# A change to a kernel

A Trainium2 kernel in raw Bass. Each change is traced through the code before it is run; then its result is given, and at the end why.

## The inputs

From the reference program:

~~~python
D_MODEL = 2048
BATCH = 1
SEQ = 128
DEPTH = 2
DEC_BATCH = 1
DEC_SEQ = 512
PAST_LEN = 128
GRID_W = 64
EPS = 1e-6
CHUNK = 64
Q_BLOCK = 128
H_A = 4
DK_A = 128
DV_A = 128
W_A = H_A * DV_A
CONV_K = 5
H_B = 8
Q_LORA = 512
KV_LORA = 256
NOPE_DIM = 128
ROPE_DIM = 64
AXIS_ROPE = ROPE_DIM // 2
DV_B = 128
W_B = H_B * DV_B
ROPE_THETA = 10000.0
SM_SCALE = (NOPE_DIM + ROPE_DIM) ** -0.5
H_C = 4
DK_C = 128
DV_C = 128
W_C = H_C * DV_C
MIX_W = W_A + W_B + W_C
SPLIT_SIZES = (H_A * DK_A, H_A * DK_A, W_A, W_A, 2 * H_A, 2 * H_A,
               Q_LORA, KV_LORA, ROPE_DIM, W_B,
               H_C * DK_C, H_C * DK_C, W_C, W_C, W_C, 2 * H_C, 2 * H_C)
N_IN = sum(SPLIT_SIZES)
kernel_name = 'hybrid_gdn_mla_mlstm_diffusion_step'
~~~

The reference program's inputs, by name, type and shape:

~~~text
x_prompt: float32 [1, 128, 2048]
x_sample: float32 [1, 512, 2048]
cache_mla_ckv: float32 [1, 2, 128, 256]
cache_mla_krope: float32 [1, 2, 128, 64]
state_gdn: float32 [1, 2, 2, 4, 128, 128]
state_mlstm_c: float32 [1, 2, 2, 4, 128, 128]
state_mlstm_n: float32 [1, 2, 2, 4, 128]
state_mlstm_m: float32 [1, 2, 2, 4]
c: float32 [1, 2048]
c_ctx: float32 [2048]
w_ada: float32 [2, 2048, 6144]
b_ada: float32 [2, 6144]
g_pre: float32 [2, 2048]
g_post: float32 [2, 2048]
w_in: float32 [2, 2048, 6496]
gdn_conv: float32 [2, 5, 1536]
gdn_a_log: float32 [2, 2, 4]
gdn_dt_bias: float32 [2, 2, 4]
gdn_norm: float32 [2, 128]
mla_q_norm: float32 [2, 512]
mla_kv_norm: float32 [2, 256]
mla_w_uq: float32 [2, 512, 1536]
mla_w_ukv: float32 [2, 256, 2048]
mlstm_b_i: float32 [2, 2, 4]
mlstm_b_f: float32 [2, 2, 4]
mlstm_norm: float32 [2, 128]
w_out: float32 [2, 2048, 2048]
~~~

## The kernel

This version passes the check below. Parts that the changes do not touch are left out, as marked.

~~~python
import itertools
import math
from contextlib import ExitStack
import numpy as np
import concourse.bass as bass
from concourse import mybir
F32 = mybir.dt.float32
F32R = mybir.dt.float32r
F16 = mybir.dt.float16
ACT = mybir.ActivationFunctionType
ALU = mybir.AluOpType
AX = mybir.AxisListType.X
# ... lines 13 to 17 left out
HALF = TOK // 2
KT = D_MODEL // P
H_A, H_B, H_C = 4, 8, 4
# ... lines 21 to 49 left out
HEADS_OF_VALUES = 4
STREAM = dict(gates=0, gdn=8 * H_A, mlstm=10 * H_C, mla_in=30, mla=H_B + H_B // 2 + H_B // HEADS_OF_VALUES, out=2 * KT)
STREAM_HALVES = sum(STREAM.values())
CELLS = 8
PIECE = 2
PARTS = 2 * CELLS // PIECE
RAW_SLOTS = 2
# ... lines 57 to 106 left out
C_ID, C_ONE, C_NEG, C_FOLD, C_ROPE = 0, 128, 256, 512, 640
# ... lines 108 to 126 left out
class Body:
# ... lines 128 to 133 left out
    def did(self, ins, label=None):
        ins.then_inc(self.stage.sems[self.me], 1)
        self.n += 1
        if label:
            self.stage.book[self.me][label] = self.n
        return ins
    def link(self, ins, label=None):
        self.did(ins, label)
        self.eng.wait_ge(self.stage.sems[self.me], self.value(self.me, self.n))
    def wait(self, who, label):
        n = self.stage.book[who].get(label, 1)
        if self.seen.get(who, 0) < n:
            self.seen[who] = n
            self.eng.wait_ge(self.stage.sems[who], self.value(who, n))
    def note(self):
        self.stage.book[self.me][""] = self.n
    def leave(self):
        self.note()
        self.eng.sem_inc(self.stage.passed, 1)
    def end(self):
# ... lines 154 to 157 left out
        self.eng.sem_inc(self.stage.passed, 1)
def build(nc, io, book):
    ctx = ExitStack()
    with ctx:
# ... lines 162 to 165 left out
        def sem(name):
            return ctx.enter_context(nc.semaphore(name))
        def stage(name, engines="pe act dve"):
            return Stage(name, {e: sem(f"{name}_{e}_steps") for e in engines.split()}, sem(f"{name}_passed"), book)
# ... lines 170 to 172 left out
        raw = sb("raw", [P, RAW_SLOTS, CELLS, P])
# ... lines 174 to 176 left out
        w_hi = sb("w_hi", [P, 2, CELLS, P], F32R)
        w_lo = sb("w_lo", [P, 2, CELLS, P], F32R)
# ... lines 179 to 194 left out
        cst = sb("small_constants", [P, 3])
        pj = [ps(f"projection{i}", [P, 2, 512]) for i in range(2)]
        wa = ps("wa", [P, 1024])
# ... lines 198 to 201 left out
        ones = con[:, C_ONE:C_ONE + P]
# ... lines 203 to 213 left out
        def wt(i):
            return W[:, i, :]
# ... lines 216 to 267 left out
        def ada_bank(c):
            return wa[:, (c % 2) * WIDE:(c % 2 + 1) * WIDE]
        def ada_turned(c):
            return wb[:, 2 * WIDE_CELLS * c:2 * WIDE_CELLS * (c + 1)]
        wide_sum = [wb[:, j * WIDE:(j + 1) * WIDE] for j in range(2)]
        def wide_columns(u):
# ... lines 274 to 279 stand in the diff
        MLA_ORDER = [1, 2, 3, 4, 0]
        MLA_SCORES = [pj[i][:, :, :].rearrange("p a n -> p (a n)") for i in range(2)]
        wa_halves, wb_halves = (x[:, :].rearrange("p (a n) -> p a n", a=2) for x in (wa, wb))
        work_flat = W[:, :, :].rearrange("p a n -> p (a n)")
        def part(at, n):
            return work_flat[:, at:at + n]
# ... lines 286 to 293 left out
        def value_bank(t):
            return ((wa_halves, wa_halves, pj[1], pj[1], wb_halves, wb_halves)[t])[:, t % 2, :]
        def head_and_tile(i):
            return i // TILES, MLA_ORDER[i % TILES]
        def value_half(g):
            return MLA_HALVES.index(("values", g))
        def plain_half(h):
            return MLA_HALVES.index(("plain", h))
        def rope_half(pair):
            return MLA_HALVES.index(("rope", pair))
        def cells_used(n):
            at = n % STREAM_HALVES - (MLA_IN_AT + STREAM["mla_in"])
            kind = MLA_HALVES[at][0] if 0 <= at < len(MLA_HALVES) else "all"
            return {"plain": PLAIN_CELLS, "rope": ROPE_CELLS}.get(kind, CELLS)
        def latent_split(l):
            return l * STREAM_HALVES + STREAM["gates"] + STREAM["gdn"] + STREAM["mlstm"] + 31
        raw_full = [sem(f"raw_full{s}") for s in range(RAW_SLOTS)]
        raw_free = [sem(f"raw_free{s}") for s in range(RAW_SLOTS)]
        ada_full = [sem(f"ada_full{s}") for s in range(QUADS)]
        ada_free = [sem(f"ada_free{s}") for s in range(QUADS)]
        wide_full = [sem(f"wide_full{s}") for s in range(WIDE_SLOTS)]
        wide_free = [sem(f"wide_free{s}") for s in range(WIDE_SLOTS)]
        wide_room = sem("wide_room")
        wide_step = sem("wide_step")
        wide_copied = sem("wide_copied")
        wide_turned = sem("wide_turned")
        wide_added = sem("wide_added")
        split_done = sem("split_done")
        split_part = sem("split_part")
        split_used = sem("split_used")
        cond_in = sem("cond_in")
        const_in = sem("const_in")
        levels_in = sem("levels_in")
        gates_in = sem("gate_weights_in")
        x_in = [sem(f"x_in{i}") for i in range(X_CHUNKS)]
        params_in = sem("params_in")
        x_ahead = sem("x_ahead")
        x_late = sem("x_late")
        rows_out = sem("rows_out")
        m0_in = sem("m0_in")
        m_out = sem("m_out_stored")
        rows_in = [sem(f"rows_in{d}") for d in range(2)]
        state_in = [sem(f"state_in{d}") for d in range(2)]
        state_out = [sem(f"state_out{d}") for d in range(2)]
        crows_in = [sem(f"mlstm_rows_in{d}") for d in range(2)]
        cstate_in = [sem(f"mlstm_state_in{d}") for d in range(2)]
# ... lines 340 to 345 stand in the diff
        s_sq = [stage("squares0", "pe act"), stage("squares1", "pe act")]
        s_norm = [stage(f"norm{l}", "pe act dve") for l in range(DEPTH)]
        s_gate = stage("gates")
        s_gdn = stage("gdn")
        s_mli = stage("mlstm_in", "pe act")
# ... lines 351 to 358 left out
        def _(sp):
# ... lines 360 to 362 left out
            def stream(n):
                if n >= RAW_SLOTS:
                    sp.wait_ge(raw_free[n % RAW_SLOTS], n // RAW_SLOTS)
                used = cells_used(n)
                sp.dma_start(raw[:, n % RAW_SLOTS, 0:used, :].rearrange("p c n -> p (c n)"),
                             io["w_stream"][n // STREAM_HALVES, n % STREAM_HALVES, :, 0:used * P])\
                    .then_inc(raw_full[n % RAW_SLOTS], 16)
            for c in range(NORM_STEPS):
# ... lines 371 to 374 left out
                if c < RAW_SLOTS:
                    stream(c)
            sp.dma_start(lvl[:, :, :, :], io["levels"]).then_inc(levels_in, 16)
            for n in range(RAW_SLOTS, DEPTH * STREAM_HALVES):
# ... lines 379 to 386 left out
        @block.gpsimd
        def _(pool):
            pool.sem_inc(split_used, 2)
            for l in range(0, DEPTH):
                for n in range(l * STREAM_HALVES, (l + 1) * STREAM_HALVES):
                    s = n % RAW_SLOTS
# ... lines 393 to 403 stand in the diff
                    pool.wait_ge(split_part, n * PARTS + 2 * used // PIECE)
                    if used < CELLS:
                        pool.sem_inc(split_part, PARTS - 2 * used // PIECE)
                    pool.sem_inc(raw_free[s], 1)
                    pool.sem_inc(split_done, 1)
                B = s_res.body("pool", pool, l)
                B.wait("act", "rstd copied")
                pool.wait_ge(x_ahead, (l + 1) * X_AHEAD * 16)
                for k in POOL_TILES:
# ... lines 413 to 415 left out
                    B.did(nc.gpsimd.tensor_tensor(xo[:, k, :], xo[:, k, :], x_tile(k), ALU.add), f"added{k}")
                B.leave()
        @block.tensor
        def _(pe):
            mm = nc.tensor.matmul
            def parts_ready(n):
                pe.wait_ge(split_done, n + 1)
            def project(out, n, second=None):
                last = None
                for half in range(2):
# ... lines 426 to 428 left out
                    for c in range(CELLS):
                        k = half * CELLS + c
                        tile = (k + CELLS) % KT if second else k
                        for a in range(2):
                            hs = slice(a * HALF, (a + 1) * HALF)
                            o = out[:, a, 0:HALF]
                            mm(o, w_hi[:, half, c, :], h_hi[:, tile, hs], start=(k == 0), stop=False)
                            mm(o, w_hi[:, half, c, :], h_lo[:, tile, hs], start=False, stop=False)
                            last = mm(o, w_lo[:, half, c, :], h_hi[:, tile, hs], start=False, stop=(k == KT - 1))
                        if c == TURN_CELL and n + half in TURN_AT:
                            wide_turn(TURN_AT[n + half])
                    if half == 0:
                        last.then_inc(split_used, 1)
                return last
            def used_and(B, last, n, label):
                last.then_inc(split_used, 1)
                pe.wait_ge(split_used, n + 2)
                B.did(pe.nop(), label)
            def wide_turn(u):
                if u in HEAD_UNITS[1::2]:
                    pe.wait_ge(s_mls.sems["dve"], (HEAD_UNITS.index(u) + 1) // 2 * H_C * s_mls.total["dve"])
                pe.wait_ge(wide_copied, 2 * (u + 1 + sum(v <= u for v in HEAD_UNITS)))
                if u:
                    pe.wait_ge(wide_added, u)
                for c in range(WIDE_CELLS):
                    for j in range(2):
                        last = mm(wide_columns(u)[:, 2 * c + j:2 * c + j + 1], wide_rows[:, j, c * P:(c + 1) * P],
                                  ones[:, 0:1], start=True, stop=True)
                last.then_inc(wide_turned, 1)
            class Ahead:
                def __init__(self, B, n, tiles):
                    self.B, self.n, self.tiles, self.at = B, n, tiles, 0
                def cells(self, count):
                    for _ in range(count):
                        j, k = divmod(self.at, KT)
# ... lines 464 to 467 left out
                        half, c = divmod(k, CELLS)
                        if c == 0:
                            parts_ready(self.n + (2 * j + half))
                        for a in range(2):
                            hs, o = slice(a * HALF, (a + 1) * HALF), pj[j % 2][:, a, 0:HALF]
                            mm(o, w_hi[:, half, c, :], h_hi[:, k, hs], start=(k == 0), stop=False)
                            mm(o, w_hi[:, half, c, :], h_lo[:, k, hs], start=False, stop=False)
                            last = mm(o, w_lo[:, half, c, :], h_hi[:, k, hs], start=False, stop=(k == KT - 1))
                        if c == CELLS - 1:
                            last.then_inc(split_used, 1)
# ... lines 478 to 480 left out
            def each_tile(out, lhs, rhs):
                last = None
                for t in range(TILES):
                    last = mm(T(out, t), T(lhs, t), T(rhs, t), start=True, stop=True)
                return last
            def each_block(out, lhs, rhs):
                last = None
                for t in range(TILES):
                    for g in range(2):
                        rows_ = slice(2 * g * BLOCK, 2 * (g + 1) * BLOCK)
                        last = mm(out[rows_, t * BLOCK:(t + 1) * BLOCK], T(lhs, t)[:, rows_], rhs(t), start=True, stop=True)
# ... lines 492 to 497 left out
            def column_sums(out, src, first=True, last=True):
                mm(out[:, 0:512], ones, src[:, 0:512], start=first, stop=last)
                return mm(out[:, 512:TOK], ones, src[:, 512:TOK], start=first, stop=last)
            def halved_sums(out, src):
                mm(out[:, 0, 0:HALF], ones, src[:, 0:HALF], start=True, stop=True)
                return mm(out[:, 1, 0:HALF], ones, src[:, HALF:TOK], start=True, stop=True)
            for l in range(0, DEPTH):
                N = s_norm[l].body("pe", pe, None)
                layer0 = int(l * STREAM_HALVES)
                A = s_ada.body("pe", pe, 0)
                def quad(c, q):
                    pe.wait_ge(ada_full[q], (c + 1) * 16)
                    for g in range(ROW_GROUPS):
                        last = mm(ada_bank(c)[g * COND_W:(g + 1) * COND_W, :], cond[:, q * ROW_GROUPS + g, :],
                                  ada_slot(q)[:, g * WIDE:(g + 1) * WIDE], start=(q == 0), stop=(q == QUADS - 1))
                    last.then_inc(ada_free[q], 1)
                def turned(c):
                    A.wait("dve", f"rows{c}")
                    for i in range(WIDE_CELLS):
                        last = mm(ada_turned(c)[:, 2 * i:2 * i + 2], wide_rows[:, c % 2, i * P:(i + 1) * P], select,
                                  start=True, stop=True)
                    A.did(last, f"turned{c}")
                def gate_cells(ks):
                    N.wait("act", f"u{ks[-1]}")
                    for a in range(2):
                        hs = slice(a * HALF, (a + 1) * HALF)
                        for k in ks:
                            g = k % ROW_GROUPS
                            last = mm(pj[1][g * GATE_W:(g + 1) * GATE_W, a, 0:HALF], gate_weights[:, k * GATE_W:(k + 1) * GATE_W],
                                      u_tile(k)[:, hs], start=(k < ROW_GROUPS), stop=(k >= KT - ROW_GROUPS))
                    N.did(last, f"gate cells{ks[-1]}")
                def q_cell(k):
# ... lines 530 to 538 left out
                    if c == CELLS - 1:
                        last.then_inc(split_used, 1)
                if l == 0:
# ... lines 542 to 572 left out
                    pe.sem_inc(wide_room, 1)
# ... lines 574 to 579 left out
                N.wait("act", "gates copied")
# ... lines 581 to 585 left out
                for j in range(1, 4):
                    if j > 1:
                        B.wait("act", f"ahead taken{j - 2}")
                    project(pj[j % 2], layer0 + STREAM["gates"] + 2 * j).then_inc(split_used, 1)
# ... lines 590 to 600 left out
                for h in range(0, H_A):
# ... lines 602 to 604 left out
                    B.wait("act", "q squared")
                    B.did(column_sums(wa, wt(9)), "q sum")
                    ahead.cells(1)
                    B.wait("act", "k squared")
# ... lines 609 to 691 left out
                    B.wait("act", "o squared")
# ... lines 693 to 696 left out
                n0_ = int(l * STREAM_HALVES + (STREAM["gates"] + STREAM["gdn"] + 8))
# ... lines 698 to 749 left out
                n0_ = int(l * STREAM_HALVES + (STREAM["gates"] + STREAM["gdn"] + STREAM["mlstm"]))
                first_unit = 0 if l == 0 else GATE_UNITS + NORM_UNITS
                for j in range(5, 15):
# ... lines 753 to 756 left out
                    project(pj[j % 2], n0_ + 2 * j).then_inc(split_used, 1)
# ... lines 758 to 773 left out
                n0_ = int(l * STREAM_HALVES + (STREAM["gates"] + STREAM["gdn"] + STREAM["mlstm"] + STREAM["mla_in"]))
# ... lines 775 to 781 left out
                def some_values(g, tiles):
                    n = n0_ + value_half(g)
                    parts_ready(n)
                    for t in tiles:
                        for k in range(KV_TILES):
                            at = k * KEYS + t * P
                            cs = slice(k * HEADS_OF_VALUES, (k + 1) * HEADS_OF_VALUES)
# ... lines 789 to 791 left out
                        if t == VALUE_TILES[-1]:
                            last.then_inc(split_used, 1)
# ... lines 794 to 804 left out
                def query_product(n, cell, out, ks):
                    parts_ready(n)
                    for k in ks:
                        for a in range(2):
                            hs = slice(a * HALF, (a + 1) * HALF)
                            last = three(out[:, a, 0:HALF], w_hi[:, n % 2, cell + k, :], w_lo[:, n % 2, cell + k, :],
                                         cqn[k][0][:, hs], cqn[k][1][:, hs], k == 0, k == Q_TILES - 1)
                    if ks[-1] == Q_TILES - 1:
                        last.then_inc(split_used, 1)
                def plain_queries(h, ks):
                    query_product(n0_ + plain_half(h), KV_TILES, wb_halves, ks)
                def rope_queries(pair, out, ks):
                    query_product(n0_ + rope_half(pair), 0, out, ks)
                def scores(i):
# ... lines 819 to 830 left out
                    for a, b, o in spans:
                        mm(MLA_SCORES[i % 2][:, o:o + b - a], T(qn, t), kn[:, a:b], start=True, stop=False)
                        last = mm(MLA_SCORES[i % 2][:, o:o + b - a], T(qp, t), k_pe[:, a:b], start=False, stop=True)
# ... lines 834 to 845 left out
                def output(i):
# ... lines 847 to 851 left out
                    vs = slice((h % HEADS_OF_VALUES) * P, (h % HEADS_OF_VALUES + 1) * P)
                    for j in range(nk):
                        last = mm(wa[:, 768:768 + P], values4[:, k0 + j, vs], T(probs_t[i % 2], j),
# ... lines 855 to 892 left out
                key_product(0, pj[0])
# ... lines 894 to 924 left out
                    pe.wait_ge(s_spl.sems["dve"], (l + 1) * s_spl.total["dve"])
                for f in range(0, KT // 2):
                    B = s_out.body("pe", pe, l * (KT // 2) + f)
                    n0_ = int(l * STREAM_HALVES + f * 4 + (STREAM_HALVES - STREAM["out"]))
                    project(pj[0], n0_, rest_split).then_inc(split_used, 1)
                    B.wait("dve", "begun")
# ... lines 931 to 940 stand in the diff
                    for k in range(KT):
                        Q.wait("act", f"square{k}")
                        for a in range(2):
                            last = mm(pj[1][:, a, 0:HALF], ones, x_tile(k)[:, a * HALF:(a + 1) * HALF],
                                      start=(k == 0), stop=(k == KT - 1))
                    Q.did(last, "sum")
                    Q.leave()
        @block.scalar
        def _(act):
            A = nc.scalar.activation
            act.preload_act_table_set("natural_log_exp_and_others")
            for i in range(X_CHUNKS):
                ks = slice(i * KT // X_CHUNKS, (i + 1) * KT // X_CHUNKS)
                act.dma_start(xo[:, ks, :], io["x"][:, ks, :]).then_inc(x_in[i], 16)
            def sigmoid(B, out, src, label):
                B.link(A(out, src, ACT.Exp, scale=-1.0))
                B.link(A(out, out, ACT.Ln, bias=1.0))
                B.did(A(out, out, ACT.Exp, scale=-1.0), label)
# ... lines 959 to 964 stand in the diff
            act.wait_ge(cond_in, 16)
            B = s_init.body("act", act, None)
            B.wait("dve", "eps")
            B.link(A(cond[:, :, 0:2], cond_t[:, :, :], ACT.Exp, scale=-1.0), "cond exp")
            B.end()
            for l in range(0, DEPTH):
# ... lines 971 to 973 left out
                if l == 0:
                    Q = s_sq[0].body("act", act, None)
                    for k in range(KT):
                        act.wait_ge(x_in[k * X_CHUNKS // KT], 16)
                        if k >= SQUARE_SLOTS:
                            Q.wait("pe", f"square used{k - SQUARE_SLOTS}")
                        Q.did(A(u_tile(k), xo[:, k, :], ACT.Square), f"square{k}")
                    Q.wait("pe", f"square used{KT - 1}")
                    rsqrt(Q, halves(wt(5)), pj[1][:, :, 0:HALF], halves(wt(4)), 1.0 / D_MODEL, "rstd")
                    Q.leave()
                N = s_norm[l].body("act", act, None)
                def high(k):
                    N.wait("act", f"u{k}")
                    N.did(A(h_hi[:, k, :], u_tile(k), ACT.Copy), f"hi{k}")
                def gate_group(k):
                    return k | 1 if l == 0 else k | 3
                for k in range(KT):
                    N.wait("dve", f"mul{k // NORM_KS if l == 0 else k // CELLS}")
# ... lines 992 to 1006 left out
                N.did(A(halves(wt(4)), pj[1][:, :, 0:HALF], ACT.Copy), "gates copied")
                N.end()
                B = s_gate.body("act", act, l)
                g = PRM["gates"]
# ... lines 1011 to 1013 left out
                def gate(at):
                    return wb_halves[at:at + 8, :, 0:HALF]
                B.did(A(halves(W[0:8, 0, :]), gate(0), ACT.Identity, bias=prm[0:8, g + 1:g + 2]))
                B.did(A(halves(W[0:8, 1, :]), gate(96), ACT.Identity, bias=prm[0:8, g + 3:g + 4]))
                B.did(A(halves(W[0:8, 15, :]), gate(64), ACT.Identity, bias=prm[0:8, g + 2:g + 3]), "i")
                B.link(A(halves(W[0:8, 14, :]), gate(32), ACT.Exp, scale=-1.0), "beta exp")
                B.link(A(W[0:8, 1, :], W[0:8, 1, :], ACT.Copy, scale=-1.0), "x")
                B.link(A(W[0:8, 2:4, :], xx, ACT.Abs))
                B.link(A(W[0:8, 2:4, :], W[0:8, 2:4, :], ACT.Exp, scale=-1.0))
# ... lines 1023 to 1029 stand in the diff
                B.link(A(W[0:8, 8:10, :], W[0:8, 8:10, :], ACT.Exp, scale=-1.0), "em exp")
                for d in range(2):
                    hs = slice(4 * d, 4 * d + 4)
                    act.dma_start(rows[0, hs, :], W[hs, 10 + 2 * d, :]).then_inc(rows_out, 16)
                    act.dma_start(rows[1, hs, :], W[hs, 14, :]).then_inc(rows_out, 16)
                    act.dma_start(rows[2, hs, :], W[hs, 2 + d, :]).then_inc(rows_out, 16)
                    act.dma_start(rows[3, hs, :], W[hs, 6 + d, :]).then_inc(rows_out, 16)
                    act.dma_start(io["new_m"][l, d, :, :], mout[hs, d:d + 1]).then_inc(rows_out, 16)
                take(B, n0_, 2, xt(6))
                take(B, n0_, 3, xt(7))
                B.wait("pe", "columns6")
                B.link(A(tokc[:, :, :, :].rearrange("p k t h -> p (k t h)"), wb[:, 0:7 * TILES * 8], ACT.Copy))
# ... lines 1042 to 1044 left out
                for h in range(0, H_A):
                    B = s_gdn.body("act", act, l * H_A + h)
                    now = int((l * H_A + h + 1) * 16)
                    n0_ = int(l * STREAM_HALVES + h * 8 + (STREAM["gates"] + 8))
                    B.wait("dve", "zeros")
                    for i in range(3):
                        B.did(A(pads[i][:, 2:2 + CTX], xt(4 + i)[:, 0:CTX], ACT.Copy))
                        B.did(A(pads[i][:, 6 + CTX:6 + TOK], xt(4 + i)[:, CTX:TOK], ACT.Copy), f"{'qkv'[i]} padded")
# ... lines 1053 to 1062 left out
                    B.did(A(wt(9), wt(0), ACT.Square), "q squared")
                    B.wait("dve", "k silu")
                    B.did(A(wt(11), wt(1), ACT.Square), "k squared")
                    for tile, kind in ((row_g[1], 0), (row_beta[1], 1)):
                        act.dma_start(tile, rows[kind, bass.ds(h + 4, 1), :].partition_broadcast(P)).then_inc(rows_in[1], 16)
                    B.wait("pe", "k sum")
# ... lines 1069 to 1071 left out
                    B.wait("pe", "q sum")
                    rsqrt(B, wt(10), wa[:, 0:TOK], wt(10), 1.0, "q rstd", DK_SCALE)
                    B.wait("act", "v padded")
                    take(B, n0_, 0, xt(4))
                    B.wait("pe", "k turned")
                    B.did(A(wt(2), wb[:, 0:TOK], ACT.Copy))
                    B.wait("pe", "v turned")
                    B.did(A(wt(3), wa[:, 0:TOK], ACT.Copy), "v turned taken")
# ... lines 1080 to 1084 left out
                    take(B, n0_, 1, xt(5))
                    def by_columns(out, src, column, label):
                        for t in range(TILES):
                            B.did(A(T(out, t), T(src, t), ACT.Copy, scale=colt[:, column, t:t + 1]), label)
# ... lines 1089 to 1092 left out
                    for v in range(SQUARE + 1, LEVELS):
                        for d in range(2):
                            B.wait("pe", f"ld{d}{v}")
                            B.did(A(PROD[d], (wa, wb)[d][:, 0:TOK], ACT.Copy), f"ld taken{d}{v}")
                        if v < LEVELS - 1:
                            take(B, n0_, 2, xt(6))
# ... lines 1099 to 1102 left out
                    for n in range(TILES):
                        for d in range(2):
                            B.wait("pe", f"vnew{d}{n}")
                            B.did(A(T(VNEW[d], visits(d)[n]), (wa, wb)[d][:, 0:P], ACT.Copy), f"vnew taken{d}{n}")
# ... lines 1107 to 1110 left out
                    take(B, n0_, 3, xt(7))
                    B.wait("dve", "o whole")
                    B.did(A(wt(6), wt(4), ACT.Square), "o squared")
                    B.wait("pe", "o sum")
# ... lines 1115 to 1121 left out
                B.did(A(halves(xt(8)), pj[0][:, :, 0:HALF], ACT.Copy))
                B.end()
                for h in range(0, H_C):
                    B = s_mls.body("act", act, l * H_C + h)
                    n0_ = int(l * STREAM_HALVES + h * 10 + (STREAM["gates"] + STREAM["gdn"] + 10))
# ... lines 1127 to 1133 left out
                    B.did(A(wt(0), xt(4), ACT.Copy, scale=DK_SCALE), "q taken")
                    B.wait("pe", "k turned")
                    B.did(A(wt(3), wa[:, 0:TOK], ACT.Copy), "k turned taken")
# ... lines 1137 to 1141 left out
                    take(B, n0_, 0, xt(4))
# ... lines 1143 to 1145 left out
                    take(B, n0_, 1, xt(5))
# ... lines 1147 to 1151 left out
                    take(B, n0_, 2, xt(6))
                    B.wait("dve", "oz ready")
                    take(B, n0_, 3, xt(7))
                    B.wait("dve", "h whole")
                    for t in range(TILES):
                        B.did(A(T(wt(4), t), T(wt(12), t), ACT.Square, accum_out=mxs[:, 0, t:t + 1]), "h squared")
                    B.wait("act", "h squared")
                    rsqrt(B, mxs[:, 2, :], mxs[:, 0, :], mxs[:, 1, :], 1.0 / P, "h rstd")
                    for t in range(TILES):
                        B.did(A(T(wt(4), t), T(wt(12), t), ACT.Copy, scale=mxs[:, 2, t:t + 1]), "h scaled")
                    take(B, n0_, 4, xt(8))
# ... lines 1163 to 1172 left out
                def squared(k, src, label):
                    B.did(A(wt(14 + 2 * (k % 2)), src, ACT.Square), label)
                for k in range(2):
                    squared(k, xt(4 + k), f"cq squared{k}")
                for j in range(5):
                    B.did(A(wt(j), xt(4 + j), ACT.Copy), f"taken{j}")
                for k in range(2, Q_TILES):
                    B.wait("dve", "cq added")
                    squared(k, xt(4 + k), f"cq squared{k}")
                n0_ = int(l * STREAM_HALVES + (STREAM["gates"] + STREAM["gdn"] + STREAM["mlstm"]))
                for j in range(5, 15):
                    if j == 14:
                        B.wait("pe", "key pe")
                        act.wait_ge(wide_added, GATE_UNITS if l == 0 else len(UNITS))
                        B.link(A(kp[:, 0:TOK], wa[:, 0:TOK], ACT.Copy), "key pe taken")
                        B.wait("dve", "ckv normed")
                        act.dma_start(io["new_ckv"][l, :, :, :], W[:, 4:6, 0:CTX]).then_inc(latent_out, 16)
                        act.wait_ge(split_used, latent_split(l))
                        for k in range(KV_TILES):
                            at = k * KEYS
                            B.did(A(h_hi[:, 4:7, :].rearrange("p a n -> p (a n)")[:, at:at + TOK], wt(4 + k), ACT.Copy),
                                  f"latent hi{Q_TILES + k}")
                        for k in range(Q_TILES):
                            B.did(A(h_hi[:, k, :], wt(k), ACT.Copy), f"latent hi{k}")
                        B.wait("act", f"latent hi{Q_TILES - 1}")
                    act.wait_ge(split_used, n0_ + 2 * j + 4)
                    if j < 7:
                        B.link(A(halves(wt(j)), pj[j % 2][:, :, 0:HALF], ACT.Copy), f"taken{j}")
                    else:
# ... lines 1202 to 1204 left out
                        B.link(A(halves(x), pj[j % 2][:, :, 0:HALF], ACT.Copy), f"taken{j}")
                        sigmoid(B, e, x, f"zb sigmoid{j}")
                    if j == 5:
                        B.wait("dve", "cq squares")
                        for k in range(KV_TILES):
                            squared(k, wt(4 + k), f"ckv squared{k}")
                    if j == 6:
                        act.dma_start(io["new_kr"][l, :, :], W[0:64, 6, 0:CTX]).then_inc(latent_out, 16)
                        B.wait("pe", "cq sum")
                        B.wait("dve", "ckv squares")
                        rsqrt(B, wt(14), wa[:, 0:TOK], wt(14), 1.0 / (Q_TILES * P), "cq rstd")
                    if j == 8:
                        B.wait("pe", "ckv sum")
# ... lines 1218 to 1224 left out
                n0_ = int(l * STREAM_HALVES + (STREAM["gates"] + STREAM["gdn"] + STREAM["mlstm"] + STREAM["mla_in"]))
                def take_values(g):
                    for t in VALUE_TILES[0::2]:
                        B.wait("pe", f"values{g}{t}")
                        B.did(A(values4[:, t, :], value_bank(t), ACT.Copy), f"v taken{g}{t}")
                def take_keys(h, src):
                    B.wait("pe", f"keys{h}")
                    B.did(A(halves(k_nope[h % 2]), src[:, :, 0:KEYS // 2], ACT.Copy), f"k nope taken{h}")
                def take_queries(h):
                    act.wait_ge(split_used, n0_ + plain_half(h) + 3)
                    B.did(A(halves(q_nope[h % 2]), wb_halves[:, :, 0:HALF], ACT.Copy), f"q nope taken{h}")
                take_values(0)
                take_keys(0, pj[0])
                take_queries(0)
                for g in range(H_B // HEADS_OF_VALUES):
                    first, end = g * PASSES, (g + 1) * PASSES
                    for i in range(first, end + 1):
# ... lines 1242 to 1249 left out
                        if i - 1 >= first:
# ... lines 1251 to 1254 left out
                            B.did(A(probs_t[(i - 1) % 2][:, 0:nk], wa[:, 0:nk], ACT.Copy), f"turned taken{i - 1}")
# ... lines 1256 to 1265 left out
                for k in range(H_B):
                    B.did(A(h_hi[:, k, :], xo[:, H_A + k, :], ACT.Copy), f"hi{k}")
# ... lines 1268 to 1273 left out
                for f in range(0, KT // 2):
                    B = s_out.body("act", act, l * (KT // 2) + f)
                    n0_ = int(l * STREAM_HALVES + f * 4 + (STREAM_HALVES - STREAM["out"]))
                    for j in range(2):
                        act.wait_ge(split_used, n0_ + 2 * j + 4)
                        B.did(A(halves(wt(j)), pj[j][:, :, 0:HALF], ACT.Square), f"square{j}")
                    B.end()
# ... lines 1281 to 1286 stand in the diff
                    act.dma_start(x_tile(k), came[:, k, :]).then_inc(x_late, 16)
                if l == 0:
                    Q = s_sq[1].body("act", act, None)
                for k in range(KT):
                    B.wait("pool" if k in POOL_TILES else "dve", f"added{k}")
                    if l == 0:
# ... lines 1293 to 1297 left out
                if l == 0:
                    Q.wait("pe", "sum")
                    Q.link(A(halves(wt(5)), pj[1][:, :, 0:HALF], ACT.Ln, bias=cst[:, 0:1], scale=1.0 / D_MODEL))
# ... lines 1301 to 1305 left out
        def _(dve):
            V = nc.vector
            tt, ts, stt = V.tensor_tensor, V.tensor_scalar, V.scalar_tensor_tensor
            def sigmoid_from_exp(B, ap, label=None):
                B.link(ts(ap, ap, 1.0, None, ALU.add))
                B.link(V.reciprocal(ap, ap), label)
            def add_wide(u):
# ... lines 1313 to 1316 left out
                V.tensor_tensor(mod[:, to:to + WIDE_CELLS, :],
                                wide_columns(u).rearrange("p (a b) -> p a b", b=2),
                                bada[:, layer, at:at + WIDE_CELLS].unsqueeze(2).to_broadcast([P, WIDE_CELLS, 2]),
                                ALU.add).then_inc(wide_added, 1)
            class Rider:
# ... lines 1322 to 1328 left out
                def pieces(self, count):
                    for _ in range(count):
                        u, k = divmod(self.at, KT)
                        i, c = divmod(self.at, WIDE_KS)
# ... lines 1333 to 1337 left out
                        for j in range(2):
# ... lines 1339 to 1341 left out
                            else:
                                dve.wait_ge(wide_step, 2 * self.at + j - 1)
                                so_far = wide_rows[:, j, :] if k == HEAD_RIDE and u in HEAD_UNITS else wide_sum[j]
                                stt(wide_sum[j], wide[:, s, c, :], cond[:, k, j:j + 1], so_far,
                                    ALU.mult, ALU.add).then_inc(wide_step, 1)
                        self.at += 1
                        if c == WIDE_KS - 1:
                            dve.wait_ge(wide_step, 2 * self.at)
                            dve.sem_inc(wide_free[s], 1)
# ... lines 1351 to 1356 left out
            B.did(V.memset(cst[:, 0:1], EPS))
            B.did(V.memset(cst[:, 1:2], math.log(DK_SCALE)))
# ... lines 1359 to 1364 left out
            for l in range(0, DEPTH):
                dve.wait_ge(params_in, (l + 1) * 16)
                dve.sem_inc(s_init.passed, 1)
# ... lines 1368 to 1371 left out
                def norm_step(c):
# ... lines 1373 to 1383 left out
                    for n, at in enumerate((ks[0], KT + ks[0])):
                        A.did(tt(mod[:, at:at + NORM_KS, :], both[:, n * NORM_KS:(n + 1) * NORM_KS, :],
                                 bada[:, 0, at:at + NORM_KS].unsqueeze(2).to_broadcast([P, NORM_KS, 2]), ALU.add), f"mod{c}")
# ... lines 1387 to 1390 left out
                def mul_part(at, n, label):
                    ks = slice(at, at + n)
                    N.link(stt(mul[:, ks, :], mod[:, KT + at:KT + at + n, :], 1.0,
                               par("g_pre", KT)[:, ks].unsqueeze(2).to_broadcast([P, n, 2]), ALU.add, ALU.mult),
# ... lines 1395 to 1405 left out
                else:
                    dve.wait_ge(wide_added, GATE_UNITS + NORM_UNITS)
                    for part in range(2):
                        mul_part(part * CELLS, CELLS, part)
# ... lines 1410 to 1597 left out
                for h in range(0, H_C):
# ... lines 1599 to 1633 left out
                    for n in range(TILES):
                        for d in range(2):
# ... lines 1636 to 1658 left out
                            done.add(t)
                    B.did(V.memset(cst[:, 2:3], 0.0), "h whole")
# ... lines 1661 to 1668 left out
                B.link(tt(wt(8), wt(14), wt(16), ALU.add), "cq added")
                for k in range(2, Q_TILES):
                    B.wait("act", f"cq squared{k}")
                    B.link(tt(wt(8), wt(8), wt(14 + 2 * (k % 2)), ALU.add), "cq squares")
# ... lines 1673 to 1675 left out
                B.link(tt(wt(7), wt(14), wt(16), ALU.add), "ckv squares")
# ... lines 1677 to 1696 left out
                dve.wait_ge(split_used, latent_split(l))
                dve.wait_ge(cache_in, (l + 1) * 32)
                for k in range(KV_TILES):
                    s = slice(k * KEYS + TOK, (k + 1) * KEYS)
# ... lines 1701 to 1703 left out
                for k in range(KV_TILES):
                    s = slice(k * KEYS, k * KEYS + TOK)
# ... lines 1706 to 1714 left out
                n0_ = int(l * STREAM_HALVES + (STREAM["gates"] + STREAM["gdn"] + STREAM["mlstm"] + STREAM["mla_in"]))
                def take_values(g):
                    for t in VALUE_TILES[1::2]:
                        if t == VALUE_TILES[-1]:
                            dve.wait_ge(split_used, n0_ + value_half(g) + 3)
# ... lines 1720 to 1722 left out
                def rope(h, src):
                    dve.wait_ge(split_used, n0_ + rope_half(h // 2) + 3)
                    own = slice(64 * (h % 2), 64 * (h % 2) + 64)
                    for ps_ in (slice(0, 64), slice(64, P)):
                        B.did(tt(halves(q_pe[h % 2][ps_, :]), src[own, :, 0:HALF], halves(con[ps_, C_ROPE:C_ROPE + TOK]),
# ... lines 1728 to 1776 left out
                for f in range(0, KT // 2):
                    B = s_out.body("dve", dve, l * (KT // 2) + f)
                    B.did(V.memset(cst[:, 2:3], 0.0), "begun")
                    if l == 0 and f and 2 * f - 1 < OUT_RIDES:
                        rider.pieces(OUT_RIDE)
                    for j in range(2):
                        B.wait("act", f"square{j}")
                        k = 2 * f + j
# ... lines 1785 to 1791 stand in the diff
                if l == 0:
                    add_wide(GATE_UNITS + NORM_UNITS - 1)
                B = s_res.body("dve", dve, l)
                B.did(V.memset(cst[:, 2:3], 0.0), "y squared")
                B.wait("act", "rstd")
                dve.wait_ge(x_ahead, (l + 1) * X_AHEAD * 16)
                own = [k for k in range(KT) if k not in POOL_TILES]
                part = (MLA_SCORES[0][:, 0:TOK], wb[:, 0:TOK])
                for i in range(0, len(own), 2):
                    for j, k in enumerate(own[i:i + 2]):
                        if i:
                            B.wait("dve", f"added{own[i - 2 + j]}")
                        B.did(tt(part[j], xo[:, k, :], wa[:, 0:TOK], ALU.mult), f"part{k}")
                    for j, k in enumerate(own[i:i + 2]):
# ... lines 1806 to 1808 left out
                        B.did(tt(xo[:, k, :], part[j], x_tile(k), ALU.add), f"added{k}")
                B.end()
def column_tiles(w, picks):
# ... lines 1812 to 1814 left out
    w = w.reshape(depth, rows_ // (CELLS * P), CELLS, P, len(picks), P)
    return w.transpose(0, 4, 1, 3, 2, 5).reshape(depth, -1, P, CELLS * P)
# ... lines 1817 to 1820 left out
def filled(w):
    fill = np.zeros(w.shape[:2] + (CELLS * P - w.shape[2],), w.dtype)
# ... lines 1823 to 1855 left out
def kernel(x_prompt, x_sample, cache_mla_ckv, cache_mla_krope, state_gdn, state_mlstm_c,
# ... lines 1857 to 1869 left out
    gates = np.concatenate([first + np.arange(8) for first in (ga, ba, ic, fc)])
# ... lines 1871 to 1902 left out
    put("gates", np.stack([a.reshape(L, 8) for a in (gdn_a_log, gdn_dt_bias, mlstm_b_i, mlstm_b_f)], axis=2))
    arrays = {
# ... lines 1905 to 1910 left out
        "w_gates": w_in[:, :, gates].reshape(L, KT, P, GATE_W).transpose(0, 2, 1, 3).reshape(L, P, KT * GATE_W),
# ... lines 1912 to 1938 left out
~~~

## The check

Each version is built for the chip and then run in the instruction-level simulator with its race detector on. The run must end, and the outputs must be finite and agree with the reference within bounds. A version can fail by a data race, a semaphore race, a deadlock, NaN or inf, wrong values, a read of memory that it has not written, or a refusal by the build. The simulator fills memory that was never written with NaN and refuses most reads of bytes that still belong to an earlier tile.

## Change 1, to the kernel above

~~~diff
--- before.py
+++ after.py
@@ -274,6 +274,10 @@
             return wa[:, 1008 + (u % 2) * 2 * WIDE_CELLS:1008 + (u % 2 + 1) * 2 * WIDE_CELLS]
         X_TILES = [2, 3, 6, 7, 9, 10, 11, 12, 13, 14, 15, 16, 0, 1, 8, 4]
         X_AHEAD = 12
+        HIGH_BY_ACT = (STREAM["gates"] + 4, STREAM["gates"] + 5)
+        def high_parts_at(n):
+            l, m = divmod(n, STREAM_HALVES)
+            return (l * len(HIGH_BY_ACT) + HIGH_BY_ACT.index(m)) * (CELLS // PIECE)
         POOL_TILES = (1, 4, 6, 9, 12, 14)
         def x_tile(k):
             return wt(X_TILES[k])
@@ -340,6 +344,7 @@
         cstate_out = [sem(f"mlstm_state_out{d}") for d in range(2)]
         cache_in = sem("cache_in")
         latent_out = sem("latent_out")
+        high_part = sem("high_part")
         y_out = sem("y_out")
         s_init = stage("init", "act dve")
         s_ada = stage("ada", "pe dve")
@@ -393,11 +398,16 @@
                     pool.wait_ge(split_used, n + 1)
                     pool.wait_ge(raw_full[s], (n // RAW_SLOTS + 1) * 16)
                     used = cells_used(n)
-                    for c in range(0, used, PIECE):
+                    by_act = n - l * STREAM_HALVES in HIGH_BY_ACT
+                    if by_act:
+                        pool.sem_inc(split_part, CELLS // PIECE)
+                    for c in range(0, 0 if by_act else used, PIECE):
                         cs = slice(c, c + PIECE)
                         nc.gpsimd.tensor_scalar(w_hi[:, s, cs, :], raw[:, s, cs, :], 1.0, None, ALU.mult).then_inc(split_part, 1)
                     for c in range(0, used, PIECE):
                         cs = slice(c, c + PIECE)
+                        if by_act:
+                            pool.wait_ge(high_part, high_parts_at(n) + c // PIECE + 1)
                         pool.wait_ge(split_part, n * PARTS + c // PIECE + 1)
                         nc.gpsimd.tensor_tensor(w_lo[:, s, cs, :], raw[:, s, cs, :],
                                                 w_hi[:, s, cs, :].bitcast(F32), ALU.subtract).then_inc(split_part, 1)
@@ -931,10 +941,16 @@
                     project(pj[1], n0_ + 2, rest_split).then_inc(split_used, 1)
                     B.did(pe.nop())
                     B.wait("dve", "taken0")
+                    if f == KT // 2 - 1:
+                        B.wait("dve", "added0")
+                        for a in range(2):
+                            mm(pj[0][:, a, 0:HALF], ones, wt(8)[:, a * HALF:(a + 1) * HALF], start=True, stop=False)
+                        B.wait("act", "square1")
                     B.leave()
                 B = s_res.body("pe", pe, l)
-                B.wait("dve", "y squared")
-                B.did(halved_sums(pj[0], wt(8)), "sum")
+                for a in range(2):
+                    last = mm(pj[0][:, a, 0:HALF], ones, wt(1)[:, a * HALF:(a + 1) * HALF], start=False, stop=True)
+                B.did(last, "sum")
                 B.leave()
                 if l == 0:
                     Q = s_sq[1].body("pe", pe, None)
@@ -959,6 +975,14 @@
             def take(B, n, j, dst):
                 act.wait_ge(split_used, n + (2 * j + 4))
                 B.did(A(halves(dst), pj[j % 2][:, :, 0:HALF], ACT.Copy), f"ahead taken{j}")
+            def high_parts(n):
+                s = n % RAW_SLOTS
+                act.wait_ge(raw_full[s], (n // RAW_SLOTS + 1) * 16)
+                act.wait_ge(split_used, n + 1)
+                act.wait_ge(split_done, n)
+                for c in range(0, CELLS, PIECE):
+                    cs = slice(c, c + PIECE)
+                    A(w_hi[:, s, cs, :], raw[:, s, cs, :], ACT.Copy).then_inc(high_part, 1)
             def rsqrt(B, out, src, tmp, scale, label, post=1.0):
                 B.link(A(tmp, src, ACT.Ln, bias=cst[:, 0:1], scale=scale))
                 B.link(A(out, tmp, ACT.Exp, scale=-0.5, bias=(cst[:, 1:2] if post != 1.0 else 0.0)), label)
@@ -1023,7 +1047,9 @@
                 B.link(A(W[0:8, 2:4, :], W[0:8, 2:4, :], ACT.Ln, bias=1.0), "log")
                 n0_ = int(l * STREAM_HALVES + STREAM["gates"])
                 take(B, n0_, 0, xt(4))
+                high_parts(n0_ + HIGH_BY_ACT[0] - STREAM["gates"])
                 take(B, n0_, 1, xt(5))
+                high_parts(n0_ + HIGH_BY_ACT[1] - STREAM["gates"])
                 B.wait("dve", "wi")
                 B.link(A(W[0:8, 6:8, :], W[0:8, 6:8, :], ACT.Exp), "wi exp")
                 B.wait("dve", "em")
@@ -1281,6 +1307,7 @@
                 B = s_res.body("act", act, l)
                 B.wait("pe", "sum")
                 B.link(A(halves(wt(4)), pj[0][:, :, 0:HALF], ACT.Ln, bias=cst[:, 0:1], scale=1.0 / D_MODEL))
+                B.wait("dve", "y squared")
                 B.did(A(wa[:, 0:TOK], wt(4), ACT.Exp, scale=-0.5), "rstd")
                 B.link(A(wt(5), wt(4), ACT.Exp, scale=-0.5), "rstd copied")
                 for k in range(X_AHEAD, KT):
@@ -1785,7 +1812,10 @@
                         for a, b, n, at in ((0, CTX, 0, 0), (CTX, HALF, 0, 1), (HALF, TOK, 1, 1)):
                             B.did(ts(xo[:, k, a:b], pj[j][:, n, a - n * HALF:b - n * HALF], mul[:, k, at:at + 1], None,
                                      ALU.mult), f"taken{j}")
-                        B.link(tt(wt(8), wt(8), wt(j), ALU.add))
+                        if f < KT // 2 - 1 or j == 0:
+                            B.link(tt(wt(8), wt(8), wt(j), ALU.add), f"added{j}")
+                        else:
+                            B.did(V.memset(cst[:, 2:3], 0.0), f"added{j}")
                         if l == 0 and j == 0 and 2 * f < OUT_RIDES:
                             rider.pieces(OUT_RIDE)
                     B.end()
~~~

### Trace

1. The diff, hunk by hunk.
- H1 defines `HIGH_BY_ACT` = (4, 5) and `high_parts_at`. H2 adds the semaphore `high_part`.
- H3: for halves 4 and 5 of a layer, gpsimd skips its `w_hi` writes, adds 4 to `split_part` and waits on `high_part` before each `w_lo` piece.
- H4: PE begins the closing column sum inside `s_out` at f=7 (pj[0], both banks, from `wt(8)`), then finishes it in `s_res` from `wt(1)`. The PE wait on "y squared" goes.
- H5 and H6: ACT gains `high_parts(n)`, called after take 0 and after take 1 in the gates stage.
- H7: ACT waits for "y squared" before writing `wa`.
- H8: DVE's last add (f=7, j=1) becomes a memset, and the step is labelled "added{j}".

2. Numbers. `STREAM_HALVES` = 0+32+40+30+14+32 = 148, which is even, so half parity equals slot in both layers. PARTS = 8 and CELLS // PIECE = 4. The halves are n=4,5 and n=152,153. `high_parts_at` gives 0, 4, 8, 12. ACT passes `n0_ + 4 - 0` with `n0_ = l*148`, the same n. It makes four increments per call, so waits 1..4, 5..8, 9..12 and 13..16 match the pieces in order.

3. `split_part` on gpsimd. At n=4 the previous half ended with a wait for 32, so `sem_inc(split_part, 4)` gives exactly 36. The waits are 33, 34, 35, 36, already met. Four `w_lo` increments reach 40 = 4*8+8, the closing wait. At n=5, 40 goes to 44, then 48. Half 6 starts at 48 in the usual way. Could these waits now be met by the wrong increment? They carry no data ordering here, since `high_part` does, and gpsimd's own `sem_inc` has already met them. Closed.

4. Does ACT overwrite a `w_hi` slot still in use? Half 4 uses slot 0, last held by half 2. `act.wait_ge(split_used, n + 1)` asks for 5: the initial 2 plus halves 0, 1, 2. PE's increment is on the last matmul of half 2, and PE matmuls complete in order, so all reads of half 2 are over. Gpsimd also read slot 0 of `w_hi` for half 2's `w_lo`; `wait_ge(split_done, n)` = 4 means halves 0..3 finished, each after its full `split_part` wait. Half 5: `split_used` 6 (half 3 used), `split_done` 5. Both readers are covered.

5. `raw`. ACT waits `raw_full[0]` >= 48 for half 4, slot 0's third load. Could the next load overwrite `raw` under ACT? The SP queue waits on `raw_free`, which gpsimd raises only after its `high_part` waits for all four pieces, and those increments are on the ACT copies themselves. The next DMA increment is therefore also later than ACT's wait. No race on the bytes or on the semaphore.

6. PE's read of ACT's `w_hi`. PE waits `split_done` >= n+1; gpsimd raises it after all `high_part` waits. The chain ACT, gpsimd, PE holds. Operand legality: ACT `Copy` into F32R of [P,2,128], SBUF to SBUF; ACT already writes `h_hi`, the F32R-style high part, that way. `w_lo` is the remainder against whatever high part was stored.

7. Deadlock over the stream? ACT: take 0 (`split_used` 4), high 4 (5 used, 4 split), take 1 (6), high 5 (6 used, 5 split). PE project j=1 uses halves 2 and 3 without needing "ahead taken". It gives 5 and 6. Gpsimd splits half 3 once half 1 is used, then half 4 once ACT has its parts, then needs high 5. PE j=2 waits "ahead taken0", issued before high 4; its second half needs high 5, which needs only half 3 used and half 4 split. PE j=3 waits "ahead taken1", issued before high 5. Any `wide_turn` inside project j=1 had to finish before take 1 in the old order too, and high 4 needs only a prefix of that. The prefix is acyclic. The same holds at 152.

8. The closing sum, pj[0]. At f=7 PE waits "taken0", then "added0". DVE's taken0 comes after ACT's "square0", so both readers of pj[0] are done before `start=True`. Each `a` is its own 2 KiB bank ([P, 2, 512] fp32), so the Trainium skill's "PSUM" rule that a first matmul clears the whole bank's written bits harms no other group. Nothing prints a write to pj[0] between the start and the `stop=True` pair in `s_res`.

9. Is the value whole? "added0" at f=7 leaves `wt(8)` with squares 0..14, and the j=1 branch no longer adds. `wt(1)` holds square 15, awaited by `B.wait("act", "square1")`. ones^T wt(8) + ones^T wt(1) is the old sum. ACT's square1 waits for the second projection, already issued by PE with its increment. No circular wait.

10. Step counts per body. DVE f<7: link is one step. f=7, j=1: `did` is one step. Equal totals, so `value` stays valid. PE adds no `did`. "added0" belongs to the `s_out` book, apart from `s_res`'s "added{k}".

11. The removed PE wait on "y squared". What did it protect? ACT's write `wa[:, 0:TOK]`, against `add_wide` reading `wide_columns` at wa 1008 and up, possibly the same bank. ACT now waits "y squared" directly before that write, and the memset stands after `add_wide` in DVE order. Gpsimd's and DVE's later use of `xo` follows "rstd" or "rstd copied", now behind the ACT wait. DVE itself waits on no ACT step of `s_res` before "y squared", so no cycle.

12. ACT's Ln now may run beside DVE's taken1. It reads pj[0] and writes `wt(4)`; DVE reads pj[1], writes `xo`, then touches `cst` and `mod`. Banks differ, and no printed line there uses `wt(4)`. DVE later writes pj[0] through `part[0]` only after "rstd", which follows the linked Ln.

13. Late x loads overwrite wt(0), wt(1), wt(8), wt(4). They are issued after "rstd copied", behind "pe sum" (PE reads of wt(8), wt(1) over) and behind DVE's add of wt(0). PE's next writes into pj[1] need squares issued after DVE's "added" steps, so taken1 is long past.

14. Forecast. No fault follows from the printed lines. The riskiest access is ACT's write of `w_hi` in a slot shared by PE and gpsimd; `split_used` >= n+1 together with `split_done` >= n closes it. The second is ACT's `wa` write, closed by the moved "y squared" wait. The body entry rules and the omitted lines leave a small doubt. A pass is expected.

Verdict before the run: it passes the check (chance of passing: 88 in 100).

### Result

The version passed the check. It also gave the right result on a Trainium2 chip.

## Why change 1 passed

A near version failed with a data race:

~~~text
PsumBankConflict: PSUM bank conflict (core 0): Activation WRITE(wa) and the earlier DVE READ(wa) both use PSUM bank 5, partitions 0-31, and nothing orders them: the earlier instruction is DVE instruction #1719 and engine Activation is only synchronized with DVE instructions through #1718.
Prior Instruction I-32879 : DVE TensorTensor wait:S[wide_turned]>=12 out=[dt.float32@mod_set+56:[[128, 128], [1, 8]]] in=[dt.float32@wa_set+1016:[[1024, 128], [1, 8]], dt.float32@b_ada_set+76:[[96, 128], [1, 4], [0, 2]]] op=AluOpType.add  update:S[wide_added]++1
[cut]
~~~

From that version to this one:

~~~diff
--- before.py
+++ after.py
@@ -1308,4 +1308,5 @@
                 B.wait("pe", "sum")
                 B.link(A(halves(wt(4)), pj[0][:, :, 0:HALF], ACT.Ln, bias=cst[:, 0:1], scale=1.0 / D_MODEL))
+                B.wait("dve", "y squared")
                 B.did(A(wa[:, 0:TOK], wt(4), ACT.Exp, scale=-0.5), "rstd")
                 B.link(A(wt(5), wt(4), ACT.Exp, scale=-0.5), "rstd copied")
~~~

The riskiest place is ACT's `A(wa[:, 0:TOK], wt(4), ACT.Exp, scale=-0.5)`. PE used to wait for DVE's "y squared" before the closing sum, so ACT's wait on PE's "sum" carried that order too. PE's printed waits before the sum now go no further than "taken0", "added0" and "square1" inside `s_out`, and "sum" no longer implies that `add_wide` has finished.

The message names that read: a TensorTensor with `wait:S[wide_turned]>=12`, reading `wa_set+1016`, 8 columns wide. For odd `u`, `wide_columns(u)` starts at 1008 + 8 = 1016. The columns fall in the second 512-column bank of `wa`, and `wa[:, 0:TOK]` reaches into it, since `column_sums` writes `512:TOK`. The columns differ, but the bank and partitions are the same. The Trainium skill's "PSUM" page states the deciding rule: two engines must be kept apart by bank and quadrant, not by address. The message reports the same conflict.

ACT was ordered through DVE #1718, and the read is #1719. The one differing line, `B.wait("dve", "y squared")`, waits on the memset that follows `add_wide` on DVE's FIFO queue, so it covers #1719. The old kernel had that cover through PE.

The trace in hindsight. The forecast was right. Step 11 decided it: it asked what the removed PE wait had protected, found the read at "wa 1008 and up", and closed it with the ACT wait. Its "possibly the same bank" is settled by the message: bank 5, columns from 1016. Step 12 says "ACT's Ln now may run beside DVE's taken1". The near version orders ACT through DVE #1718, the instruction before the `add_wide` read, and no DVE wait stands there between body entry and the Exp. So the "taken1" steps come before the Ln as well, through ACT's `B.end()` of the `s_out` body. Step 2's 148 halves and step 9's squares 0 to 14 recount correctly. The simulator pass leaves no race open there, and the chip result was right.

To carry over. When a wait moves to an earlier or narrower point on one engine, list what a third engine inherited through it, and check PSUM accesses by whole bank and quadrant, even where the columns are disjoint.
